# A change to a kernel

A Trainium2 kernel in Tile. Each change is traced through the code before it is run; then its result is given, and at the end why.

## The inputs

From the reference program:

~~~python
D_MODEL = 2048
BATCH = 1
SEQ = 128
DEPTH = 1
DEC_BATCH = 1
DEC_SEQ = 512
PAST_LEN = 128
GRID_W = 64
H_A = 16
HEAD_A = 64
W_A = H_A * HEAD_A
H_B = 16
W_B = 1024
BLK_B = W_B // H_B
CONV_W = 4
CONV_PAD_L = 2
CONV_PAD_R = CONV_W - 1 - CONV_PAD_L
LORA_DEC = 96
LORA_ICLR = 96
LORA_VRES = 64
LRU_C = 8.0
RMS_EPS = 1e-6
GN_EPS = 64e-5
N_IN = 4 * W_A + 2 * W_B + 2 * D_MODEL
SPLITS = (W_A, 2 * W_A, 3 * W_A, 4 * W_A, 4 * W_A + W_B, 4 * W_A + 2 * W_B, 4 * W_A + 2 * W_B + D_MODEL)
kernel_name = 'bidir_rwkv7_rglru_prefix_diffusion_step'
_drawn_inputs = setup_inputs
def setup_inputs(seed: int = 0) -> dict:
    key = jax.random.key(seed)
    ks = iter(jax.random.split(key, 48))
    L, D = DEPTH, D_MODEL
    def nrm(shape, s):
        return jax.random.normal(next(ks), shape, jnp.float32) * s
    def uni(shape, lo, hi):
        return jax.random.uniform(next(ks), shape, jnp.float32, lo, hi)
    inp = {}
    inp['x_prompt'] = nrm((BATCH, SEQ, D), 1.0)
    inp['x_sample'] = nrm((DEC_BATCH, DEC_SEQ, D), 1.0)
    inp['c'] = nrm((DEC_BATCH, D), 1.0)
    inp['state_rwkv'] = nrm((DEC_BATCH, L, 2, H_A, HEAD_A, HEAD_A), 0.5)
    inp['state_lru'] = nrm((DEC_BATCH, L, 2, W_B), 0.5)
    inp['c_ctx'] = nrm((D,), 1.0)
    inp['norm_g'] = 1.0 + nrm((L, D), 0.1)
    inp['ada_w'] = nrm((L, D, 3 * D), 0.5 * D ** -0.5)
    inp['ada_b'] = nrm((L, 3 * D), 0.02)
    inp['w_in'] = nrm((L, D, N_IN), D ** -0.5)
    inp['mu_rkv'] = uni((L, 3, W_A), 0.0, 1.0)
    inp['dec_w0'] = uni((L, 2, W_A), -3.0, 1.0)
    inp['dec_w1'] = nrm((L, 2, D, LORA_DEC), D ** -0.5)
    inp['dec_w2'] = nrm((L, 2, LORA_DEC, W_A), 0.5 * LORA_DEC ** -0.5)
    inp['iclr_w0'] = nrm((L, 2, W_A), 0.5)
    inp['iclr_w1'] = nrm((L, 2, D, LORA_ICLR), D ** -0.5)
    inp['iclr_w2'] = nrm((L, 2, LORA_ICLR, W_A), 0.5 * LORA_ICLR ** -0.5)
    inp['vres_w0'] = nrm((L - 1, W_A), 0.5)
    inp['vres_w1'] = nrm((L - 1, D, LORA_VRES), D ** -0.5)
    inp['vres_w2'] = nrm((L - 1, LORA_VRES, W_A), 0.5 * LORA_VRES ** -0.5)
    inp['k_k'] = 0.85 + nrm((L, W_A), 0.05)
    inp['k_a'] = 1.0 + nrm((L, W_A), 0.05)
    inp['r_k'] = nrm((L, H_A, HEAD_A), 0.1)
    inp['lnx_g'] = 1.0 + nrm((L, W_A), 0.1)
    inp['lnx_b'] = nrm((L, W_A), 0.02)
    inp['w_out_a'] = nrm((L, W_A, D), W_A ** -0.5)
    inp['conv_w'] = nrm((L, CONV_W, W_B), CONV_W ** -0.5)
    inp['conv_b'] = nrm((L, W_B), 0.02)
    inp['gr_w'] = nrm((L, 2, H_B, BLK_B, BLK_B), BLK_B ** -0.5)
    inp['gr_b'] = nrm((L, 2, W_B), 0.02)
    inp['gi_w'] = nrm((L, 2, H_B, BLK_B, BLK_B), BLK_B ** -0.5)
    inp['gi_b'] = nrm((L, 2, W_B), 0.02)
    a_root = uni((L, 2, W_B), 0.9, 0.999) ** (1.0 / LRU_C)
    inp['lru_lambda'] = jnp.log(a_root) - jnp.log1p(-a_root)
    inp['w_out_b'] = nrm((L, W_B, D), W_B ** -0.5)
    inp['w_out'] = nrm((L, D, D), D ** -0.5)
    inp['final_g'] = 1.0 + nrm((D,), 0.1)
    return inp
def setup_inputs(seed=0):
    import zlib
    import numpy as np
    out = dict(_drawn_inputs(seed))
    spreads = {}
    factors = {'state_rwkv': 6.058,
     'lnx_g': 5.235,
     'lnx_b': 29.386,
     'gr_b': 8.0,
     'gi_b': 7.472,
     'state_lru': 2.947}
    for name, (base, spread) in spreads.items():
        noise = np.random.default_rng([zlib.crc32(name.encode()), seed]).standard_normal(out[name].shape)
        drawn = base * np.exp(spread * noise) if base else spread * noise
        out[name] = __import__('jax').numpy.asarray(drawn.astype(out[name].dtype))
    for name, factor in factors.items():
        out[name] = (out[name] * factor).astype(out[name].dtype)
    return out
~~~

## The kernel

This version passes the check below. Parts that the changes do not touch are left out, as marked.

~~~python
from contextlib import ExitStack
import math
import numpy as np
import concourse.bass as bass
import concourse.tile as tile
from concourse import mybir
from concourse._compat import with_exitstack
F32 = mybir.dt.float32
F32R = mybir.dt.float32r
AF = mybir.ActivationFunctionType
ALU = mybir.AluOpType
PSUM = bass.MemoryType.PSUM
DRAM = bass.MemoryType.DRAM
P = 128
D = 2048
KT = D // P
WA = 1024
NT = WA // P
TS = 512
TP = 128
T = TS + TP
HT = T // 2
CH = 64
NC = T // CH
LR = 96
SLOT = 660
RMS_EPS = 1e-6
GN_EPS = 64e-5
DECAY = math.exp(-0.5)
PAR = ["mu0", "mu1", "mu2", "k_k", "k_a", "r_k", "lnx_g", "lnx_b", "cw0", "cw1", "cw2", "cw3", "conv_b",
       "dw0", "dw1", "iw0", "iw1", "grb0", "grb1", "gib0", "gib1", "lam0", "lam1", "h00", "h01"]
NPAR = len(PAR)
C_ID, C_ONE, C_BLK, C_MSK, C_SEL, C_SCAN = 0, 128, 256, 384, 640, 642
C_END = C_SCAN + T
HB = CH // 2
NB = 4 * NC
def _consts():
    c = np.zeros((P, C_END), np.float32)
    p = np.arange(P)
    j = (p % CH)[:, None]
    t = np.arange(CH)[None, :]
    c[:, C_ID:C_ID + P] = np.eye(P)
    c[:, C_ONE:C_ONE + P] = 1.0
    c[:, C_BLK:C_BLK + P] = (p[:, None] // CH == p[None, :] // CH)
    c[:, C_MSK:C_MSK + 256] = np.concatenate([j < t, j <= t, j > t, j >= t], 1)
    c[:, C_SEL:C_SEL + 2] = p[:, None] % 32 == np.arange(2)[None, :]
    c[:, C_SCAN:C_SCAN + T] = np.arange(T)[None, :] % CH != 0
    return c
# ... lines 49 to 53 left out
    def wtiles(w, m):
        k, n = w.shape
        return w.reshape(k // (8 * P), 8, P, n // m, m).transpose(3, 0, 2, 1, 4).reshape(n // m, k // (8 * P), P, 8 * m)
# ... lines 57 to 83 left out
OUTS = {"y_out": (KT, P, T), "s_out": (NT, P, 2, CH), "h_out": (P, 2, NT)}
@with_exitstack
def step_kernel(ctx: ExitStack, tc: tile.TileContext, xt, w_in, w_a, w_b, w_o, lw1, lw2, ada_w, ada_b, cond, gains,
                par, gw, s0, cst, y_out, s_out, h_out):
    nc = tc.nc
    V, S, G, PE = nc.vector, nc.scalar, nc.gpsimd, nc.tensor
    ctx.enter_context(tc.manual_schedule())
    keep = ctx.enter_context(tc.tile_pool(name="keep", bufs=1))
    wpool = ctx.enter_context(tc.tile_pool(name="wpool", bufs=3))
    dram = ctx.enter_context(tc.tile_pool(name="dram", bufs=1, space=DRAM))
    pp = ctx.enter_context(tc.tile_pool(name="pp", bufs=2, space=PSUM))
    pr = ctx.enter_context(tc.tile_pool(name="pr", bufs=4, space=PSUM))
    def ps2():
        return pp.tile([P, 2, 512], F32, tag="pj", name="pj")
    def ps1():
        return pr.tile([P, 512], F32, tag="rw", name="rw")
    c = keep.tile([P, C_END], F32, name="c")
    nc.sync.dma_start(c, cst)
    ident, ones, blk = c[:, C_ID:C_ID + P], c[:, C_ONE:C_ONE + P], c[:, C_BLK:C_BLK + P]
    sel = c[:, C_SEL:C_SEL + 2]
    smask = c[:, C_SCAN:C_SCAN + T]
    pt = keep.tile([P, NPAR, NT], F32, name="pt")
    gn = keep.tile([P, 2, KT], F32, name="gn")
    adb = keep.tile([P, 3, KT], F32, name="adb")
    mod = keep.tile([P, 3, KT, 2], F32, name="mod")
    hfin = keep.tile([P, 2, NT], F32, name="hfin")
    epsr = keep.tile([P, 2], F32, name="epsr")
    dv = keep.tile([P, 19, NT], F32, name="dv")
    sp4 = keep.tile([P, 2, NT], F32, name="sp4")
    sp4n = keep.tile([P, 2, NT], F32, name="sp4n")
    def pc(name, i):
        k = PAR.index(name)
        return pt[:, k, i:i + 1]
    def dc(k, i):
        return dv[:, k, i:i + 1]
    def derive(pool):
# ... lines 120 to 127 left out
        t0, t1, t2 = (pool.tile([P, 2, NT], F32, name=f"t{k}") for k in range(3))
# ... lines 129 to 138 left out
        V.tensor_tensor(t2, t2, t0, ALU.mult)
        V.tensor_scalar(t1, lam, -4.0, 0.0, ALU.mult, ALU.max)
        V.tensor_scalar(t2, t2, 8.0, None, ALU.mult)
        V.tensor_tensor(sp4, t1, t2, ALU.add)
        V.tensor_scalar(sp4n, sp4, -1.0, None, ALU.mult)
    side, waiting = [], []
    pace = [0.0, 1.0]
    def later(n, fn):
        waiting.append([n, fn])
    def advance():
        for w in waiting:
            w[0] -= 1
        for w in [w for w in waiting if w[0] <= 0]:
            waiting.remove(w)
            w[1]()
    def tick():
        advance()
        pace[0] += pace[1]
        while pace[0] >= 1.0:
            pace[0] -= 1.0
            while side:
                try:
                    next(side[0])
                    break
                except StopIteration:
                    side.pop(0)
    def drain():
        while side:
            try:
                next(side[0])
            except StopIteration:
                side.pop(0)
            advance()
        while waiting:
            advance()
    stream = []
    def add(ap, nk):
        r = []
        for h in range(nk // 8):
            for q in range(2):
                stream.append((ap[h], q))
                r.append(len(stream) - 1)
        return r
# ... lines 182 to 187 left out
    M_AFTER = 2
    hosts, nm = [], 0
    for i in range(NT):
        n = 3 if i < NT - 1 else 2 * KT - nm - M_AFTER
        seq = [("m", nm + k) for k in range(n)]
        nm += n
        if i < NT - 1:
            seq += [("r", i + 1), ("k", i + 1), ("v", i + 1)]
        seq += [("ga", i)]
        hosts.append(seq)
    off = {"r": 0, "k": NT, "v": 2 * NT, "ga": 3 * NT, "m": 6 * NT}
    order = [(q, 0) for q in "rkv"] + [h for s in hosts for h in s] + [("m", 2 * KT - M_AFTER + k) for k in range(M_AFTER)]
    for n, i in order:
        jobs[n, i] = add(w_in[off[n] + i], 16)
# ... lines 202 to 208 left out
    def fetch(j):
        while pos[0] < min(j, len(stream)):
            ap, q = stream[pos[0]]
            if q == 0:
                r = wpool.tile([P, 8 * P], F32, tag="wr", name="wr")
                nc.sync.dma_start(r, ap)
                raws[pos[0]] = raws[pos[0] + 1] = r
            pos[0] += 1
    def split(j):
        while pos[1] < min(j, len(stream)):
            k = pos[1]
            r = raws.pop(k)[:, 4 * P * stream[k][1]:4 * P * (stream[k][1] + 1)]
            h = wpool.tile([P, 4 * P], F32R, tag="wh", name="wh")
            lo = wpool.tile([P, 4 * P], F32R, tag="wl", name="wl")
            S.activation(h, r, AF.Copy)
            V.tensor_tensor(lo, r, h.bitcast(F32), ALU.subtract)
            parts[k] = (h, lo)
            pos[1] += 1
    def piece(j, xs, hs, k0, nk, ticks=True):
        fetch(j + 6)
        split(j + 3)
        h, lo = parts.pop(j)
        for q in range(4):
            k = k0 + q
            xh, xl = xs[k]
            wh, wl = h[:, q * P:(q + 1) * P], lo[:, q * P:(q + 1) * P]
            for a, (w, x) in enumerate(((wh, xh), (wh, xl), (wl, xh))):
                for s in range(2):
                    PE.matmul(hs[s][:, :HT], w, x[:, s * HT:(s + 1) * HT],
                              start=(k == 0 and a == 0), stop=(k == nk - 1 and a == 2))
            if ticks and q % 2:
                tick()
    def product(key, xs):
        js = jobs[key]
        ps = ps2()
        for n, j in enumerate(js):
            piece(j, xs, [ps[:, 0], ps[:, 1]], 4 * n, 4 * len(js))
        return ps
    def halves(t):
        return t[:, :T].rearrange("p (a b) -> p a b", a=2)
    def chunks(t, n=CH):
        return t[:, :T].rearrange("p (c n) -> p c n", n=n)
    xs = []
    for k in range(KT):
        xs.append((keep.tile([P, T], F32R, name=f"xh{k}"), keep.tile([P, T], F32R, name=f"xl{k}")))
    mstack = ExitStack()
    sc = mstack.enter_context(tc.tile_pool(name="cpool", bufs=1)).tile([P, KT, 32], F32, name="sc")
    def modulation(third, n, pool, bufs, ps):
        pm = ps()
        for g in range(4):
            wt = pool.tile([P, 4, 512], F32, tag="adaw", name="adaw", bufs=bufs)
            nc.sync.dma_start(wt, ada_w[third, n, g].rearrange("p (q c) -> p q c", q=4))
            yield
            for q in range(4):
                PE.matmul(pm[32 * q:32 * q + 32, :], sc[:, 4 * g + q], wt[:, q], start=(g == 0), stop=(g == 3),
                          skip_group_check=True, tile_position=(0, 32 * q))
        ms = pool.tile([P, 512], F32, tag="ms", name="ms", bufs=2)
        S.activation(ms, pm, AF.Copy)
        yield
        pq = ps()
        for b in range(4):
            PE.matmul(pq[:, 2 * b:2 * b + 2], ms[:, P * b:P * (b + 1)], sel, start=True, stop=True)
        bias = adb[:, third, 4 * n:4 * n + 4].unsqueeze(2).to_broadcast([P, 4, 2])
        V.tensor_tensor(mod[:, third, 4 * n:4 * n + 4], pq[:, 0:8].rearrange("p (b s) -> p b s", s=2), bias, ALU.add)
    hid_raw = []
    with tc.tile_pool(name="start", bufs=1) as st:
        ct = st.tile([P, KT, 2], F32, name="ct")
        nc.sync.dma_start(ct, cond)
        xr = st.tile([P, KT, T], F32, name="xr")
# ... lines 278 to 286 left out
        for k in range(KT):
            sq = st.tile([P, T], F32, tag="sq", name="sq", bufs=2)
# ... lines 289 to 291 left out
        rstd = st.tile([P, T], F32, name="rstd")
# ... lines 293 to 297 left out
        derive(st)
        acc = [ps2(), ps2(), None]
        acc = [[a[:, 0], a[:, 1]] for a in acc[:2]]
        acc.append([ps1(), ps1()])
        for n in range(4):
            fetch(6 * (n // 2) + 6)
            for third in range(2):
                for _ in modulation(third, n, st, 3, ps1):
                    pass
            kn = slice(4 * n, 4 * n + 4)
            V.tensor_scalar(mod[:, 1, kn], mod[:, 1, kn], 1.0, None, ALU.add)
            V.tensor_tensor(mod[:, 1, kn], mod[:, 1, kn], gn[:, 0, kn].unsqueeze(2).to_broadcast([P, 4, 2]), ALU.mult)
# ... lines 310 to 317 left out
    thl = [[dram.tile([P, T], F32, name=f"thl{i}_{w}") for w in range(4)] for i in range(NT)]
    yad = [dram.tile([P, T], F32, name=f"yad{i}") for i in range(NT)]
    ybd = [dram.tile([P, T], F32, name=f"ybd{i}") for i in range(NT)]
    thm = [dram.tile([P, T], F32, name=f"thm{i}") for i in range(2 * KT)]
    early = {}
    with tc.tile_pool(name="lru", bufs=1) as lp:
        def slot(name):
            return lp.tile([P, SLOT], F32, tag="ls", name=name, bufs=20)
        w2 = lp.tile([LR, 4, WA], F32, name="w2")
# ... lines 327 to 343 left out
        def lora(i):
            for w in range(4):
                th = slot("th")
                for s in range(2):
                    p_ = ps1()
                    PE.matmul(p_[:, :HT], w2[:, w, i * P:(i + 1) * P], hid[w][:LR, s * HT:(s + 1) * HT],
                              start=True, stop=True)
                    S.activation(th[:, s * HT:(s + 1) * HT], p_[:, :HT], AF.Tanh, scale=0.5, bias=dc(9 + w, i))
                later(2, lambda w=w, th=th: nc.sync.dma_start(thl[i][w], th[:, :T]))
                yield
        def lru(i, xb, sg):
            o1 = TS + 3
            gwt = lp.tile([P, 4, P], F32, tag="gwt", name="gwt", bufs=2)
# ... lines 357 to 411 left out
        def gates():
            for n in range(4):
                yield from modulation(2, n, lp, 2, ps1)
                yield
        pace[1] = 1.2
        for i in range(NT):
            side.append(lora(i))
            xb = slot("xb")
            o1 = TS + 3
            G.memset(xb[:, 0:2], 0.0)
# ... lines 422 to 430 left out
            V.scalar_tensor_tensor(halves(sg), halves(sg), 1.0, ps[:, :, :HT], ALU.add, ALU.mult)
            side.append(lru(i, xb, sg))
            if i == 1:
                side.append(gates())
        pace[1] = 2.0
        early["r"] = product(("r", 0), xs)
        drain()
        nc.sync.dma_start(h_out, hfin)
    mstack.close()
    mpool = ctx.enter_context(tc.tile_pool(name="mpool", bufs=1))
    scr = [[[dram.tile([4, NC, HB, HB], F32, name=f"scr{i}_{d}_{w}") for w in range(3)] for d in range(2)]
           for i in range(2)]
    with tc.tile_pool(name="rwkv", bufs=1) as rp:
        def slot(name):
            return rp.tile([P, SLOT], F32, tag="rs", name=name, bufs=11)
        def mixed(q, i):
            ps = early.pop("rkv"[q], None) if i == 0 else None
            if ps is None:
                ps = product(("rkv"[q], i), xs)
            z = slot("z")
            zr = z[:, :528].rearrange("p (r n) -> p r n", n=66)
            zp = z[:, 528:658]
            G.memset(zr[:, :, 0:1], 0.0)
            G.memset(zr[:, :, 65:66], 0.0)
            G.memset(zp[:, 0:1], 0.0)
            G.memset(zp[:, 129:130], 0.0)
            S.activation(zr[:, 0:5, 1:65], ps[:, 0, :HT].rearrange("p (r n) -> p r n", n=64), AF.Copy)
            S.activation(zr[:, 5:8, 1:65], ps[:, 1, :192].rearrange("p (r n) -> p r n", n=64), AF.Copy)
            S.activation(zp[:, 1:129], ps[:, 1, 192:HT], AF.Copy)
            o = slot("rkv"[q])
            S.activation(halves(o), ps[:, :, :HT], AF.Copy, scale=dc(q, i))
            s = slot("sh")
            sv = chunks(s)
            V.tensor_tensor(sv[:, 0:8], zr[:, :, 0:64], zr[:, :, 2:66], ALU.add)
            V.tensor_tensor(sv[:, 1:8], sv[:, 1:8], zr[:, 0:7, 1:65], ALU.add)
            V.tensor_tensor(sv[:, 0:7], sv[:, 0:7], zr[:, 1:8, 1:65], ALU.add)
            V.tensor_tensor(s[:, TS:T], zp[:, 0:128], zp[:, 2:130], ALU.add)
            V.scalar_tensor_tensor(o[:, :TS], s[:, :TS], dc(3 + q, i), o[:, :TS], ALU.mult, ALU.add)
            V.scalar_tensor_tensor(o[:, TS:T], s[:, TS:T], dc(6 + q, i), o[:, TS:T], ALU.mult, ALU.add)
            return o
        gate_a = {}
        mask = [c[:, C_MSK + P * d:C_MSK + P * (d + 1)].rearrange("p (a t) -> p a t", a=2) for d in range(2)]
        qm = [rp.tile([P, NC, CH], F32, name=f"qm{d}") for d in range(2)]
        xn, xi = (rp.tile([P, HB, HB], F32, name=n) for n in ("xn", "xi"))
        for t in (*qm, xn, xi):
            G.memset(t, 0.0)
        NV = 64 + NB
        def hd(e):
            return slice(CH * e, CH * e + CH)
        def rwkv(i, r, k, v):
            th = []
            def load(d):
                for w in (d, 2 + d):
                    t = slot("th")
                    nc.sync.dma_start(t[:, :T], thl[i][w])
                    th.append(t)
            load(0)
            nk = slot("nk")
            V.tensor_scalar(nk[:, :T], k[:, :T], dc(18, i), None, ALU.mult)
            q = slot("q")
            S.activation(q[:, :T], nk[:, :T], AF.Square)
            yield
            yield
            pq = [ps1(), ps1()]
            for s in range(2):
                PE.matmul(pq[s][:, :HT], blk, q[:, s * HT:(s + 1) * HT], start=True, stop=True)
            for s in range(2):
                S.activation(q[:, s * HT:(s + 1) * HT], pq[s][:, :HT], AF.Sqrt)
            pcs = rp.tile([P, 8, 4], F32, tag="pcs", name="pcs", bufs=1)
            vc = rp.tile([P, NC, CH], F32, tag="vc", name="vc", bufs=1)
            st4s = [rp.tile([P, NC, 2, 2, CH], F32, tag=f"st4{d}", name="st4") for d in range(2)]
            rbs = [rp.tile([P, NC, CH], F32, tag=f"rb{d}", name="rb") for d in range(2)]
            toks = [rp.tile([P, NC, 2, CH], F32, tag=f"tok{d}", name="tok") for d in range(2)]
            ats = [None, None]
            bks = [None, None]
            kd_ = [None, None]
            kds = [None]
            def decay(d):
                t = th[2 * d]
                V.tensor_scalar(t[:, :T], t[:, :T], 1.0, None, ALU.add)
                cum = slot("cum")
                ca, cb = cum[:, :T], t[:, :T]
                if d:
                    ca, cb = ca[:, ::-1], cb[:, ::-1]
                V.tensor_tensor_scan(ca, smask, cb, 0.0, ALU.mult, ALU.add)
                th[2 * d] = cum
            def powers(d):
                cum = th[2 * d]
                pw = slot("pw")
                pv_ = pw[:, :NC * 65].rearrange("p (c n) -> p c n", n=65)
                pin = pv_[:, :, 1:65] if d == 0 else pv_[:, :, 0:64]
                pex = pv_[:, :, 0:64] if d == 0 else pv_[:, :, 1:65]
                G.memset(pv_[:, :, 0:1] if d == 0 else pv_[:, :, 64:65], 1.0)
                S.activation(pin, chunks(cum), AF.Exp, scale=-0.5 * DECAY)
                S.activation(cum[:, :T], cum[:, :T], AF.Exp, scale=0.5 * DECAY)
                pe_ = pv_[:, :, 64] if d == 0 else pv_[:, :, 0]
                if d == 0:
                    G.tensor_copy(pcs[:, :, 0], pe_[:, 0:8])
                    G.tensor_copy(pcs[:, 0:2, 2], pe_[:, 8:10])
                else:
                    G.tensor_copy(pcs[:, :, 1], pe_[:, 7::-1])
                    G.tensor_copy(pcs[:, 0:2, 3], pe_[:, 9:7:-1])
                return pin, pex
            def keys(d):
                t = th[2 * d + 1]
                kd = slot("kd")
                V.tensor_scalar(kd[:, :T], t[:, :T], 1.0, dc(17, i), ALU.subtract, ALU.mult)
                V.scalar_tensor_tensor(kd[:, :T], kd[:, :T], 1.0, k[:, :T], ALU.add, ALU.mult)
                V.scalar_tensor_tensor(t[:, :T], t[:, :T], 1.0, nk[:, :T], ALU.add, ALU.mult)
                kd_[d] = kd
            def over(d, e):
                if e == 0:
                    bks[d] = rp.tile([P, NC, 2, CH], F32, tag="bk", name="bk", bufs=1)
                sl, cum = hd(e), th[2 * d]
                V.scalar_tensor_tensor(bks[d][sl, :, e], chunks(th[2 * d + 1])[sl], -0.5, chunks(cum)[sl], ALU.mult,
                                       ALU.mult)
                V.tensor_tensor(bks[d][sl, :, 1 - e], chunks(kd_[d])[sl], chunks(cum)[sl], ALU.mult)
            def decayed(d, e, pin, pex):
                sl = hd(e)
                V.tensor_tensor(st4s[d][sl, :, e, 0], chunks(nk)[sl], pex[sl], ALU.mult)
                V.tensor_tensor(st4s[d][sl, :, e, 1], chunks(r)[sl], pin[sl], ALU.mult)
            def pairs(d, n0):
                nn = min(4, NC - n0)
                st4, bk = st4s[d], bks[d]
                pa, pb = ps1(), ps1()
                for n in range(n0, n0 + nn):
                    x = P * (n - n0)
                    for e in range(2):
                        sl, so = hd(e), hd(1 - e)
                        rhs = st4[sl, n, e].rearrange("p a t -> p (a t)")
                        PE.matmul(pa[sl, x:x + P], bk[sl, n, e], rhs, start=True, stop=True)
                        PE.matmul(pb[so, x:x + P], bk[sl, n, 1 - e], rhs, start=True, stop=True)
                m = nn * P
                mb = mask[d].unsqueeze(1).to_broadcast([P, nn, 2, CH])
                pav = pa[:, :m].rearrange("p (c a t) -> p c a t", a=2, t=CH)
                V.tensor_tensor(chunks(ats[d])[:, n0:n0 + nn], pav[:, :, 0], mb[:, :, 0], ALU.mult)
                V.tensor_tensor(rbs[d][:, n0:n0 + nn], pav[:, :, 1], mb[:, :, 1], ALU.mult)
                for e in range(2):
                    so = hd(1 - e)
                    V.tensor_tensor(st4[so, n0:n0 + nn, e],
                                    pb[so, :m].rearrange("p (c a t) -> p c a t", a=2, t=CH), mb[so], ALU.mult)
            def turned(d, n0):
                pt_ = [ps1(), ps1()]
                for n in range(n0, n0 + 5):
                    for e in range(2):
                        y = CH * (n - n0)
                        PE.transpose(pt_[e][:, y:y + CH], bks[d][hd(e), n].rearrange("p a t -> p (a t)"),
                                     ident[hd(e), hd(e)])
                for e in range(2):
                    S.activation(toks[d][:, n0:n0 + 5, e], pt_[e][:, :HT].rearrange("p (c t) -> p c t", t=CH), AF.Copy)
            decay(0)
            yield
            pv = [ps1(), ps1()]
            for n in range(NC):
                o = pv[n // 5]
                x = CH * (n % 5)
                for e in range(2):
                    PE.matmul(o[hd(1 - e), x:x + CH], v[hd(e), n * CH:(n + 1) * CH], ident[hd(e), hd(e)], start=True,
                              stop=True)
            for s in range(2):
                S.activation(vc[:, 5 * s:5 * s + 5], pv[s][:, :HT].rearrange("p (c n) -> p c n", n=CH), AF.Copy)
            pin, pex = powers(0)
            V.tensor_scalar(q[:, :T], q[:, :T], 1e-12, None, ALU.max)
            V.reciprocal(q[:, :T], q[:, :T])
            yield
            V.tensor_tensor(nk[:, :T], nk[:, :T], q[:, :T], ALU.mult)
            yield
            keys(0)
            yield
            decayed(0, 0, pin, pex)
            decayed(0, 1, pin, pex)
            load(1)
            yield
            over(0, 0)
            over(0, 1)
            kds[0] = kd_[0]
            yield
            sa = scr[i % 2]
            for d in range(2):
                ats[d] = slot("at")
                pairs(d, 0)
                if d == 0:
                    decay(1)
                yield
                turned(d, 0)
                if d == 0:
                    pin, pex = powers(1)
                yield
                pairs(d, 4)
                if d == 0:
                    keys(1)
                yield
                turned(d, 5)
                if d == 0:
                    decayed(1, 0, pin, pex)
                yield
                pairs(d, 8)
                if d == 0:
                    decayed(1, 1, pin, pex)
                yield
                def send(d=d):
                    for e in range(2):
                        for b in range(2):
                            p0 = CH * e + HB * b
                            nc.sync.dma_start(sa[d][0][2 * e + b].rearrange("n r c -> r n c"),
                                              chunks(ats[d])[p0:p0 + HB, :, HB * b:HB * (b + 1)])
                later(1, send)
                if d == 0:
                    over(1, 0)
                    over(1, 1)
                    V.tensor_tensor(kds[0][:, :T], kds[0][:, :T], kd_[1][:, :T], ALU.add)
                    V.scalar_tensor_tensor(kds[0][:, :T], kds[0][:, :T], pc("r_k", i), r[:, :T], ALU.mult, ALU.mult)
                    yield
                    yield
            yield
            nc.sync.dma_start(xn[0:NB], sa[0][0].rearrange("g n r c -> (g n) r c"))
            nc.sync.dma_start(xi[64:NV], sa[1][0].rearrange("g n r c -> (g n) r c"))
            yield
            yield
            S.activation(xn[64:NV], xi[64:NV].rearrange("p t j -> p j t"), AF.Copy)
            S.activation(xi[0:NV], xn[0:NV].rearrange("p j t -> p t j"), AF.Copy)
            yield
            for j in range(1, HB - 1):
                m = HB - 1 - j
                t = rp.tile([P, 240], F32, tag="tmp", name="tmp", bufs=1)[:NV, :m * j].rearrange("p (t s) -> p t s", s=j)
                V.tensor_tensor(t, xn[:NV, j, j + 1:].unsqueeze(2).to_broadcast([NV, m, j]),
                                xi[:NV, j, :j].unsqueeze(1).to_broadcast([NV, m, j]), ALU.mult)
                V.tensor_tensor(xi[:NV, j + 1:, :j], xi[:NV, j + 1:, :j], t, ALU.add)
                if j % 5 == 0:
                    yield
            G.memset(xi[:NV].rearrange("p t s -> p (t s)")[:, ::HB + 1], 1.0)
            S.activation(xn[:NV], xi[:NV].rearrange("p t s -> p s t"), AF.Copy)
            yield
            for d in range(2):
# ... lines 665 to 710 left out
            sc_ = rp.tile([P, 4, CH], F32, tag="sc", name="sc_", bufs=2)
            nc.sync.dma_start(sc_[:, 0:2], s0[i])
            G.memset(sc_[:, 2:4], 0.0)
            def values(s):
                svt = rp.tile([P, 4, 2, CH], F32, tag="sv", name="svt", bufs=2)
                for e in range(2):
                    G.tensor_copy(svt[hd(1 - e), 0, e], vc[hd(1 - e), s])
                    G.tensor_copy(svt[hd(1 - e), 1, e], vc[hd(1 - e), 7 - s])
                    if s < 2:
                        G.tensor_copy(svt[hd(1 - e), 2, e], vc[hd(1 - e), 8 + s])
                        G.tensor_copy(svt[hd(1 - e), 3, e], vc[hd(1 - e), 9 - s])
                return svt
# ... lines 723 to 726 left out
            for s in range(8):
# ... lines 728 to 734 left out
                for x in range(np_):
                    for e in range(2):
                        PE.matmul(py[hd(e), x * CH:(x + 1) * CH], svt[:, x, e], st4s[x % 2][:, ch[x], e, 1],
                                  start=(x == 0), stop=False, skip_group_check=True)
                xt_ = rp.tile([P, 4, CH], F32, tag="xt", name="xt_", bufs=2)
                S.activation(xt_[:, :np_], px[:, :np_ * CH].rearrange("p (a n) -> p a n", n=CH), AF.Copy)
                if s < 7:
                    svn = values(s + 1)
# ... lines 743 to 765 left out
                if s < 7:
                    so_ = rp.tile([P, 4, CH], F32, tag="sc", name="sc_", bufs=2)
# ... lines 768 to 786 left out
                elif s == 1:
                    V.tensor_tensor(yc[:, 9:7:-1], yc[:, 9:7:-1], pys[:, 2:4], ALU.add)
                yield
            yield
            pm, pb = [ps1(), ps1()], [ps1(), ps1()]
            for s in range(2):
                PE.matmul(pm[s][:, :HT], blk, ysum[:, s * HT:(s + 1) * HT], start=True, stop=True)
                PE.matmul(pb[s][:, :HT], blk, kds[0][:, s * HT:(s + 1) * HT], start=True, stop=True)
            sq = slot("gsq")
            for s in range(2):
                h = slice(s * HT, (s + 1) * HT)
                V.scalar_tensor_tensor(ysum[:, h], pm[s][:, :HT], -1.0 / CH, ysum[:, h], ALU.mult, ALU.add)
                V.tensor_tensor(v[:, h], v[:, h], pb[s][:, :HT], ALU.mult)
            S.activation(sq[:, :T], ysum[:, :T], AF.Square)
            yield
            yield
            pm = [ps1(), ps1()]
            for s in range(2):
                PE.matmul(pm[s][:, :HT], blk, sq[:, s * HT:(s + 1) * HT], start=True, stop=True)
            for s in range(2):
                S.activation(sq[:, s * HT:(s + 1) * HT], pm[s][:, :HT], AF.Sqrt, scale=1.0 / CH, bias=epsr[:, 1:2])
            yield
            V.reciprocal(sq[:, :T], sq[:, :T])
            yield
            V.scalar_tensor_tensor(ysum[:, :T], ysum[:, :T], pc("lnx_g", i), sq[:, :T], ALU.mult, ALU.mult)
            V.scalar_tensor_tensor(ysum[:, :T], ysum[:, :T], pc("lnx_b", i), v[:, :T], ALU.add, ALU.add)
            while i not in gate_a:
                yield
            ga = gate_a.pop(i)
            V.scalar_tensor_tensor(ysum[:, :T], ysum[:, :T], 0.5, ga[:, :T], ALU.mult, ALU.mult)
            later(2, lambda: nc.sync.dma_start(yad[i], ysum[:, :T]))
        def merge_gate(j):
            ps = product(("m", j), xs)
            t = mpool.tile([P, T], F32, tag="g", name="g")
            S.activation(halves(t), ps[:, :, :HT], AF.Tanh, scale=0.5)
            later(2, lambda: nc.sync.dma_start(thm[j], t))
        pace[:] = [0.0, 1.25]
        rkv = {q: mixed(n, 0) for n, q in enumerate("rkv")}
        for i in range(NT):
            side.append(rwkv(i, rkv["r"], rkv["k"], rkv["v"]))
            nxt = {}
            for n, j in hosts[i]:
                if n in "rkv":
                    nxt[n] = mixed("rkv".index(n), j)
                elif n == "m":
                    merge_gate(j)
                else:
                    ps = product((n, j), xs)
                    t = slot("ga")
# ... lines 836 to 840 left out
    with tc.tile_pool(name="outp", bufs=1) as op:
        ab_ = {}
        def branches():
            for n, src in (("b", ybd), ("a", yad)):
                for i in range(NT):
                    t = op.tile([P, T], F32, tag="yr", name="yr", bufs=4)
                    nc.sync.dma_start(t, src[i])
                    h, lo = op.tile([P, T], F32R, name=f"y{n}h{i}"), op.tile([P, T], F32R, name=f"y{n}l{i}")
                    S.activation(h, t, AF.Copy)
                    V.tensor_tensor(lo, t, h.bitcast(F32), ALU.subtract)
                    ab_[n, i] = (h, lo)
                    yield
        pace[:] = [0.0, 1.0]
        side.append(branches())
        for k in range(M_AFTER):
            merge_gate(2 * KT - M_AFTER + k)
        drain()
        for n in range(KT):
            ta, tb = (op.tile([P, T], F32, tag="yr", name="thx", bufs=4) for _ in range(2))
# ... lines 860 to 869 left out
    with tc.tile_pool(name="fin", bufs=1) as fp:
        gh = fp.tile([P, KT, 2], F32, name="gh")
        V.tensor_scalar(gh, mod[:, 2], 0.5, None, ALU.mult)
        out = []
        acc = fp.tile([P, T], F32, name="acc")
        for n in range(KT):
            o = fp.tile([P, T], F32, name=f"o{n}")
# ... lines 877 to 883 left out
            else:
                t = fp.tile([P, T], F32, tag="fsq", name="fsq", bufs=2)
# ... lines 886 to 891 left out
        rs = fp.tile([P, T], F32, name="rs")
# ... lines 893 to 897 left out
def kernel(**inputs):
# ... lines 899 to 902 left out
    args = {k: nc.dram_tensor(k, a.shape, mybir.dt.from_np(a.dtype), kind="ExternalInput").ap()
            for k, a in arrays.items()}
    args.update({k: nc.dram_tensor(k, s, F32, kind="ExternalOutput").ap() for k, s in OUTS.items()})
# ... lines 906 to 914 left out
~~~

## The check

Each version is built for the chip and then run in the instruction-level simulator with its race detector on. The run must end, and the outputs must be finite and agree with the reference within bounds. A version can fail by a data race, a semaphore race, a deadlock, NaN or inf, wrong values, a read of memory that it has not written, or a refusal by the build. The simulator fills memory that was never written with NaN and refuses most reads of bytes that still belong to an earlier tile. Tile gives a tile its slot at its first write; tiles of one tag take their slots in the order in which the code first writes them, while other ready work may be reordered; a deadlock over slots is found when the kernel is built.

## Change 1, to the kernel above

~~~diff
--- before.py
+++ after.py
@@ -23,6 +23,7 @@
 CH = 64
 NC = T // CH
 LR = 96
+PACE = 0.55
 SLOT = 660
 RMS_EPS = 1e-6
 GN_EPS = 64e-5
@@ -141,7 +142,7 @@
         V.tensor_scalar(t2, t2, 8.0, None, ALU.mult)
         V.tensor_tensor(sp4, t1, t2, ALU.add)
         V.tensor_scalar(sp4n, sp4, -1.0, None, ALU.mult)
-    side, waiting = [], []
+    side, back, waiting = [], [], []
     pace = [0.0, 1.0]
     def later(n, fn):
         waiting.append([n, fn])
@@ -151,24 +152,25 @@
         for w in [w for w in waiting if w[0] <= 0]:
             waiting.remove(w)
             w[1]()
+    def step(queue):
+        while queue:
+            try:
+                next(queue[0])
+                return
+            except StopIteration:
+                queue.pop(0)
     def tick():
-        advance()
         pace[0] += pace[1]
         while pace[0] >= 1.0:
             pace[0] -= 1.0
-            while side:
-                try:
-                    next(side[0])
-                    break
-                except StopIteration:
-                    side.pop(0)
+            advance()
+            step(side)
+            step(back)
     def drain():
-        while side:
-            try:
-                next(side[0])
-            except StopIteration:
-                side.pop(0)
+        while side or back:
             advance()
+            step(side)
+            step(back)
         while waiting:
             advance()
     stream = []
@@ -193,7 +195,7 @@
         nm += n
         if i < NT - 1:
             seq += [("r", i + 1), ("k", i + 1), ("v", i + 1)]
-        seq += [("ga", i)]
+        seq.append(("ga", i))
         hosts.append(seq)
     off = {"r": 0, "k": NT, "v": 2 * NT, "ga": 3 * NT, "m": 6 * NT}
     order = [(q, 0) for q in "rkv"] + [h for s in hosts for h in s] + [("m", 2 * KT - M_AFTER + k) for k in range(M_AFTER)]
@@ -210,7 +212,7 @@
         while pos[0] < min(j, len(stream)):
             ap, q = stream[pos[0]]
             if q == 0:
-                r = wpool.tile([P, 8 * P], F32, tag="wr", name="wr")
+                r = wpool.tile([P, 8 * P], F32, tag="wr", name="wr", bufs=2)
                 nc.sync.dma_start(r, ap)
                 raws[pos[0]] = raws[pos[0] + 1] = r
             pos[0] += 1
@@ -225,7 +227,7 @@
             parts[k] = (h, lo)
             pos[1] += 1
     def piece(j, xs, hs, k0, nk, ticks=True):
-        fetch(j + 6)
+        fetch(j + 4)
         split(j + 3)
         h, lo = parts.pop(j)
         for q in range(4):
@@ -236,7 +238,7 @@
                 for s in range(2):
                     PE.matmul(hs[s][:, :HT], w, x[:, s * HT:(s + 1) * HT],
                               start=(k == 0 and a == 0), stop=(k == nk - 1 and a == 2))
-            if ticks and q % 2:
+            if ticks:
                 tick()
     def product(key, xs):
         js = jobs[key]
@@ -300,7 +302,7 @@
         acc = [[a[:, 0], a[:, 1]] for a in acc[:2]]
         acc.append([ps1(), ps1()])
         for n in range(4):
-            fetch(6 * (n // 2) + 6)
+            fetch(4)
             for third in range(2):
                 for _ in modulation(third, n, st, 3, ps1):
                     pass
@@ -413,7 +415,7 @@
             for n in range(4):
                 yield from modulation(2, n, lp, 2, ps1)
                 yield
-        pace[1] = 1.2
+        pace[1] = 0.6
         for i in range(NT):
             side.append(lora(i))
             xb = slot("xb")
@@ -432,7 +434,7 @@
             side.append(lru(i, xb, sg))
             if i == 1:
                 side.append(gates())
-        pace[1] = 2.0
+        pace[1] = 1.0
         early["r"] = product(("r", 0), xs)
         drain()
         nc.sync.dma_start(h_out, hfin)
@@ -442,7 +444,7 @@
            for i in range(2)]
     with tc.tile_pool(name="rwkv", bufs=1) as rp:
         def slot(name):
-            return rp.tile([P, SLOT], F32, tag="rs", name=name, bufs=11)
+            return rp.tile([P, SLOT], F32, tag="rs", name=name, bufs=13)
         def mixed(q, i):
             ps = early.pop("rkv"[q], None) if i == 0 else None
             if ps is None:
@@ -477,14 +479,24 @@
         NV = 64 + NB
         def hd(e):
             return slice(CH * e, CH * e + CH)
-        def rwkv(i, r, k, v):
+        ready = {}
+        def load(i, d):
             th = []
-            def load(d):
-                for w in (d, 2 + d):
-                    t = slot("th")
-                    nc.sync.dma_start(t[:, :T], thl[i][w])
-                    th.append(t)
-            load(0)
+            for w in (d, 2 + d):
+                t = slot("th")
+                nc.sync.dma_start(t[:, :T], thl[i][w])
+                th.append(t)
+            return th
+        def cumulate(t, d):
+            V.tensor_scalar(t[:, :T], t[:, :T], 1.0, None, ALU.add)
+            cum = slot("cum")
+            ca, cb = cum[:, :T], t[:, :T]
+            if d:
+                ca, cb = ca[:, ::-1], cb[:, ::-1]
+            V.tensor_tensor_scan(ca, smask, cb, 0.0, ALU.mult, ALU.add)
+            return cum
+        def normed(i, k):
+            th = load(i, 0)
             nk = slot("nk")
             V.tensor_scalar(nk[:, :T], k[:, :T], dc(18, i), None, ALU.mult)
             q = slot("q")
@@ -496,6 +508,20 @@
                 PE.matmul(pq[s][:, :HT], blk, q[:, s * HT:(s + 1) * HT], start=True, stop=True)
             for s in range(2):
                 S.activation(q[:, s * HT:(s + 1) * HT], pq[s][:, :HT], AF.Sqrt)
+            yield
+            th[0] = cumulate(th[0], 0)
+            yield
+            V.tensor_scalar(q[:, :T], q[:, :T], 1e-12, None, ALU.max)
+            for s in range(2):
+                h = slice(s * HT, (s + 1) * HT)
+                V.reciprocal(q[:, h], q[:, h])
+                yield
+            V.tensor_tensor(nk[:, :T], nk[:, :T], q[:, :T], ALU.mult)
+            ready[i] = (nk, th)
+        def rwkv(i, r, k, v):
+            while i not in ready:
+                yield
+            nk, th = ready.pop(i)
             pcs = rp.tile([P, 8, 4], F32, tag="pcs", name="pcs", bufs=1)
             vc = rp.tile([P, NC, CH], F32, tag="vc", name="vc", bufs=1)
             st4s = [rp.tile([P, NC, 2, 2, CH], F32, tag=f"st4{d}", name="st4") for d in range(2)]
@@ -505,15 +531,6 @@
             bks = [None, None]
             kd_ = [None, None]
             kds = [None]
-            def decay(d):
-                t = th[2 * d]
-                V.tensor_scalar(t[:, :T], t[:, :T], 1.0, None, ALU.add)
-                cum = slot("cum")
-                ca, cb = cum[:, :T], t[:, :T]
-                if d:
-                    ca, cb = ca[:, ::-1], cb[:, ::-1]
-                V.tensor_tensor_scan(ca, smask, cb, 0.0, ALU.mult, ALU.add)
-                th[2 * d] = cum
             def powers(d):
                 cum = th[2 * d]
                 pw = slot("pw")
@@ -536,8 +553,10 @@
                 kd = slot("kd")
                 V.tensor_scalar(kd[:, :T], t[:, :T], 1.0, dc(17, i), ALU.subtract, ALU.mult)
                 V.scalar_tensor_tensor(kd[:, :T], kd[:, :T], 1.0, k[:, :T], ALU.add, ALU.mult)
+                kd_[d] = kd
+            def rates(d):
+                t = th[2 * d + 1]
                 V.scalar_tensor_tensor(t[:, :T], t[:, :T], 1.0, nk[:, :T], ALU.add, ALU.mult)
-                kd_[d] = kd
             def over(d, e):
                 if e == 0:
                     bks[d] = rp.tile([P, NC, 2, CH], F32, tag="bk", name="bk", bufs=1)
@@ -549,23 +568,25 @@
                 sl = hd(e)
                 V.tensor_tensor(st4s[d][sl, :, e, 0], chunks(nk)[sl], pex[sl], ALU.mult)
                 V.tensor_tensor(st4s[d][sl, :, e, 1], chunks(r)[sl], pin[sl], ALU.mult)
-            def pairs(d, n0):
+            def pairs(d, n0, first, second):
                 nn = min(4, NC - n0)
                 st4, bk = st4s[d], bks[d]
-                pa, pb = ps1(), ps1()
+                pa, pb = ps1() if first else None, ps1() if second else None
                 for n in range(n0, n0 + nn):
                     x = P * (n - n0)
                     for e in range(2):
-                        sl, so = hd(e), hd(1 - e)
-                        rhs = st4[sl, n, e].rearrange("p a t -> p (a t)")
-                        PE.matmul(pa[sl, x:x + P], bk[sl, n, e], rhs, start=True, stop=True)
-                        PE.matmul(pb[so, x:x + P], bk[sl, n, 1 - e], rhs, start=True, stop=True)
+                        rhs = st4[hd(e), n, e].rearrange("p a t -> p (a t)")
+                        if first:
+                            PE.matmul(pa[hd(e), x:x + P], bk[hd(e), n, e], rhs, start=True, stop=True)
+                        if second:
+                            PE.matmul(pb[hd(1 - e), x:x + P], bk[hd(e), n, 1 - e], rhs, start=True, stop=True)
                 m = nn * P
                 mb = mask[d].unsqueeze(1).to_broadcast([P, nn, 2, CH])
-                pav = pa[:, :m].rearrange("p (c a t) -> p c a t", a=2, t=CH)
-                V.tensor_tensor(chunks(ats[d])[:, n0:n0 + nn], pav[:, :, 0], mb[:, :, 0], ALU.mult)
-                V.tensor_tensor(rbs[d][:, n0:n0 + nn], pav[:, :, 1], mb[:, :, 1], ALU.mult)
-                for e in range(2):
+                if first:
+                    pav = pa[:, :m].rearrange("p (c a t) -> p c a t", a=2, t=CH)
+                    V.tensor_tensor(chunks(ats[d])[:, n0:n0 + nn], pav[:, :, 0], mb[:, :, 0], ALU.mult)
+                    V.tensor_tensor(rbs[d][:, n0:n0 + nn], pav[:, :, 1], mb[:, :, 1], ALU.mult)
+                for e in range(2 if second else 0):
                     so = hd(1 - e)
                     V.tensor_tensor(st4[so, n0:n0 + nn, e],
                                     pb[so, :m].rearrange("p (c a t) -> p c a t", a=2, t=CH), mb[so], ALU.mult)
@@ -578,7 +599,15 @@
                                      ident[hd(e), hd(e)])
                 for e in range(2):
                     S.activation(toks[d][:, n0:n0 + 5, e], pt_[e][:, :HT].rearrange("p (c t) -> p c t", t=CH), AF.Copy)
-            decay(0)
+            def send(d):
+                for e in range(2):
+                    for b in range(2):
+                        p0 = CH * e + HB * b
+                        nc.sync.dma_start(sa[d][0][2 * e + b].rearrange("n r c -> r n c"),
+                                          chunks(ats[d])[p0:p0 + HB, :, HB * b:HB * (b + 1)])
+            sa = scr[i % 2]
+            pin, pex = powers(0)
+            keys(0)
             yield
             pv = [ps1(), ps1()]
             for n in range(NC):
@@ -589,74 +618,66 @@
                               stop=True)
             for s in range(2):
                 S.activation(vc[:, 5 * s:5 * s + 5], pv[s][:, :HT].rearrange("p (c n) -> p c n", n=CH), AF.Copy)
-            pin, pex = powers(0)
-            V.tensor_scalar(q[:, :T], q[:, :T], 1e-12, None, ALU.max)
-            V.reciprocal(q[:, :T], q[:, :T])
-            yield
-            V.tensor_tensor(nk[:, :T], nk[:, :T], q[:, :T], ALU.mult)
-            yield
-            keys(0)
-            yield
+            rates(0)
             decayed(0, 0, pin, pex)
+            yield
             decayed(0, 1, pin, pex)
-            load(1)
             yield
             over(0, 0)
             over(0, 1)
             kds[0] = kd_[0]
-            yield
-            sa = scr[i % 2]
-            for d in range(2):
-                ats[d] = slot("at")
-                pairs(d, 0)
-                if d == 0:
-                    decay(1)
-                yield
-                turned(d, 0)
-                if d == 0:
-                    pin, pex = powers(1)
-                yield
-                pairs(d, 4)
-                if d == 0:
-                    keys(1)
-                yield
-                turned(d, 5)
-                if d == 0:
-                    decayed(1, 0, pin, pex)
-                yield
-                pairs(d, 8)
-                if d == 0:
-                    decayed(1, 1, pin, pex)
-                yield
-                def send(d=d):
-                    for e in range(2):
-                        for b in range(2):
-                            p0 = CH * e + HB * b
-                            nc.sync.dma_start(sa[d][0][2 * e + b].rearrange("n r c -> r n c"),
-                                              chunks(ats[d])[p0:p0 + HB, :, HB * b:HB * (b + 1)])
-                later(1, send)
-                if d == 0:
-                    over(1, 0)
-                    over(1, 1)
-                    V.tensor_tensor(kds[0][:, :T], kds[0][:, :T], kd_[1][:, :T], ALU.add)
-                    V.scalar_tensor_tensor(kds[0][:, :T], kds[0][:, :T], pc("r_k", i), r[:, :T], ALU.mult, ALU.mult)
-                    yield
-                    yield
-            yield
+            th += load(i, 1)
+            yield
+            ats[0] = slot("at")
+            pairs(0, 0, True, True)
+            yield
+            turned(0, 0)
+            th[2] = cumulate(th[2], 1)
+            yield
+            pairs(0, 4, True, True)
+            pin, pex = powers(1)
+            yield
+            turned(0, 5)
+            keys(1)
+            yield
+            pairs(0, 8, True, True)
+            rates(1)
+            yield
+            later(1, lambda: send(0))
+            decayed(1, 0, pin, pex)
+            yield
+            decayed(1, 1, pin, pex)
+            yield
+            over(1, 0)
+            over(1, 1)
             nc.sync.dma_start(xn[0:NB], sa[0][0].rearrange("g n r c -> (g n) r c"))
+            yield
+            ats[1] = slot("at")
+            for n0 in (0, 4, 8):
+                pairs(1, n0, True, False)
+                yield
+            send(1)
+            V.tensor_tensor(kds[0][:, :T], kds[0][:, :T], kd_[1][:, :T], ALU.add)
+            V.scalar_tensor_tensor(kds[0][:, :T], kds[0][:, :T], pc("r_k", i), r[:, :T], ALU.mult, ALU.mult)
+            yield
             nc.sync.dma_start(xi[64:NV], sa[1][0].rearrange("g n r c -> (g n) r c"))
-            yield
+            pairs(1, 0, False, True)
+            yield
+            turned(1, 0)
             yield
             S.activation(xn[64:NV], xi[64:NV].rearrange("p t j -> p j t"), AF.Copy)
             S.activation(xi[0:NV], xn[0:NV].rearrange("p j t -> p t j"), AF.Copy)
             yield
+            rest = [lambda: turned(1, 5), lambda: pairs(1, 4, False, True), lambda: pairs(1, 8, False, True)]
             for j in range(1, HB - 1):
                 m = HB - 1 - j
                 t = rp.tile([P, 240], F32, tag="tmp", name="tmp", bufs=1)[:NV, :m * j].rearrange("p (t s) -> p t s", s=j)
                 V.tensor_tensor(t, xn[:NV, j, j + 1:].unsqueeze(2).to_broadcast([NV, m, j]),
                                 xi[:NV, j, :j].unsqueeze(1).to_broadcast([NV, m, j]), ALU.mult)
                 V.tensor_tensor(xi[:NV, j + 1:, :j], xi[:NV, j + 1:, :j], t, ALU.add)
-                if j % 5 == 0:
+                if j % 3 == 0:
+                    if rest and j % 6 == 3:
+                        rest.pop(0)()
                     yield
             G.memset(xi[:NV].rearrange("p t s -> p (t s)")[:, ::HB + 1], 1.0)
             S.activation(xn[:NV], xi[:NV].rearrange("p t s -> p s t"), AF.Copy)
@@ -736,7 +757,7 @@
                     for e in range(2):
                         PE.matmul(py[hd(e), x * CH:(x + 1) * CH], svt[:, x, e], st4s[x % 2][:, ch[x], e, 1],
                                   start=(x == 0), stop=False, skip_group_check=True)
-                xt_ = rp.tile([P, 4, CH], F32, tag="xt", name="xt_", bufs=2)
+                xt_ = rp.tile([P, 4, CH], F32, tag="xt", name="xt_", bufs=1)
                 S.activation(xt_[:, :np_], px[:, :np_ * CH].rearrange("p (a n) -> p a n", n=CH), AF.Copy)
                 if s < 7:
                     svn = values(s + 1)
@@ -787,11 +808,12 @@
                 elif s == 1:
                     V.tensor_tensor(yc[:, 9:7:-1], yc[:, 9:7:-1], pys[:, 2:4], ALU.add)
                 yield
-            yield
+            back.append(norm(i, ysum, kds[0], v))
+        def norm(i, ysum, kds, v):
             pm, pb = [ps1(), ps1()], [ps1(), ps1()]
             for s in range(2):
                 PE.matmul(pm[s][:, :HT], blk, ysum[:, s * HT:(s + 1) * HT], start=True, stop=True)
-                PE.matmul(pb[s][:, :HT], blk, kds[0][:, s * HT:(s + 1) * HT], start=True, stop=True)
+                PE.matmul(pb[s][:, :HT], blk, kds[:, s * HT:(s + 1) * HT], start=True, stop=True)
             sq = slot("gsq")
             for s in range(2):
                 h = slice(s * HT, (s + 1) * HT)
@@ -799,15 +821,16 @@
                 V.tensor_tensor(v[:, h], v[:, h], pb[s][:, :HT], ALU.mult)
             S.activation(sq[:, :T], ysum[:, :T], AF.Square)
             yield
-            yield
             pm = [ps1(), ps1()]
             for s in range(2):
                 PE.matmul(pm[s][:, :HT], blk, sq[:, s * HT:(s + 1) * HT], start=True, stop=True)
             for s in range(2):
                 S.activation(sq[:, s * HT:(s + 1) * HT], pm[s][:, :HT], AF.Sqrt, scale=1.0 / CH, bias=epsr[:, 1:2])
             yield
-            V.reciprocal(sq[:, :T], sq[:, :T])
-            yield
+            for s in range(2):
+                h = slice(s * HT, (s + 1) * HT)
+                V.reciprocal(sq[:, h], sq[:, h])
+                yield
             V.scalar_tensor_tensor(ysum[:, :T], ysum[:, :T], pc("lnx_g", i), sq[:, :T], ALU.mult, ALU.mult)
             V.scalar_tensor_tensor(ysum[:, :T], ysum[:, :T], pc("lnx_b", i), v[:, :T], ALU.add, ALU.add)
             while i not in gate_a:
@@ -820,14 +843,20 @@
             t = mpool.tile([P, T], F32, tag="g", name="g")
             S.activation(halves(t), ps[:, :, :HT], AF.Tanh, scale=0.5)
             later(2, lambda: nc.sync.dma_start(thm[j], t))
-        pace[:] = [0.0, 1.25]
-        rkv = {q: mixed(n, 0) for n, q in enumerate("rkv")}
+        pace[:] = [0.0, PACE]
+        rkv = {}
+        for n, q in enumerate("rkv"):
+            rkv[q] = mixed(n, 0)
+            if q == "k":
+                back.append(normed(0, rkv[q]))
         for i in range(NT):
             side.append(rwkv(i, rkv["r"], rkv["k"], rkv["v"]))
             nxt = {}
             for n, j in hosts[i]:
                 if n in "rkv":
                     nxt[n] = mixed("rkv".index(n), j)
+                    if n == "k":
+                        back.append(normed(j, nxt[n]))
                 elif n == "m":
                     merge_gate(j)
                 else:
@@ -850,7 +879,7 @@
                     V.tensor_tensor(lo, t, h.bitcast(F32), ALU.subtract)
                     ab_[n, i] = (h, lo)
                     yield
-        pace[:] = [0.0, 1.0]
+        pace[:] = [0.0, 0.5]
         side.append(branches())
         for k in range(M_AFTER):
             merge_gate(2 * KT - M_AFTER + k)
~~~

### Trace

1. Hunks, in order.
- `PACE = 0.55`; new `back` queue and `step`; `tick` now calls `advance` once per paced step.
- `seq.append`: same list.
- Tag `wr` goes from 3 slots to 2; `fetch(j + 4)`; a tick after every `q`; the start phase calls `fetch(4)`.
- LRU paces are halved.
- Tag `rs` goes from 11 slots to 13.
- `load`, `cumulate`, `normed` leave `rwkv` (tags `rs`, `rw`; handed over through `ready`).
- `keys` is split into `keys` and `rates`; `pairs` gets `first`/`second` (`rw` banks, `st4`, `rb`, `at`).
- The `rwkv` body is reordered: `send`, `xn`, `xi`, the `rest` list.
- Tag `xt` goes from 2 slots to 1; the tail becomes `norm` on `back`; reciprocals run in halves.
- `normed` is queued after each `k`; output pace is 0.5.

2. Does `wr` need a third slot? `fetch(4)` writes the raws of entries (0,1) and (2,3), and repeats do nothing. Piece 0 splits entries 0 to 2, finishing raw (0,1). Piece 1 calls `fetch(5)` and writes raw (4,5) while only (2,3) is live. For odd j, raw (j+3) is written when splitting has reached j+1, so (j+1,j+2) is the one other live raw. For even j, `pos[0]` only moves across a `q == 1` entry. `split(j + 3)` stays below `fetch(j + 4)`, so `raws.pop` finds its key, and `min(j, len(stream))` bounds the last trip. Two slots are enough.

3. Pacing. A product has 16 ticks: 9.6 steps at 0.6 (8 × 1.2 before), and 8.8 at `PACE`. `later(2, ...thm[j], t)` fires two steps after `merge_gate`, and the single `g` slot is next written 8.8 steps later. In the output phase that gap is 8 steps. `drain` still ends with `while waiting`. The body of `lru` and lines 836 to 840 are left out.

4. Can the generators block each other? `rwkv(i)` yields until `ready[i]`, and `normed(i)` needs seven steps on `back`. `norm(i)` may sit in front of it yielding on `gate_a`, but `("ga", i)` is produced by the main loop, which waits on neither queue. `tick` and `drain` step both queues, so the trace ends.

5. Indices of `th`. `load(i, 0)` gives w = 0, 2; `th += load(i, 1)` appends w = 1, 3. So `th[2 * d]` and `th[2 * d + 1]` mean what they meant. `keys(d)` reads `t` before `rates(d)` overwrites it, for both d. `ready[i] = (nk, th)` follows the multiply by the reciprocal, so `rates` and `decayed` see the normalised `nk`. The halves 0:320 and 320:640 cover T = 640.

6. Is scratch read before `send` writes it? `later(1, lambda: send(0))` is set at step s, `advance` runs it at the start of s+1, and the load of `xn[0:NB]` is traced at s+2. By then `pairs(0, 0/4/8)` have written chunks 0:4, 4:8, 8:10 of `ats[0]`. `send(1)` follows the three `pairs(1, n0, True, False)` and precedes the `xi[64:NV]` load (64:104). `scr` is a set of pool tiles, so Tile draws the store-to-load wait. `sa` is bound before either call.

7. Split `pairs`. The matmuls read `st4[hd(e), n, e]`; the second part writes `st4[hd(1 - e), ..., e]`, the other 64 partitions, so delaying it leaves the `rhs` intact. `rest` pops at j = 3, 9, 15 (`j % 6 == 3`), which empties all three before the loop ends at j = 30. The single `bk` slot: `over(1, 0)` follows `turned(0, 5)` and `pairs(0, 8)`, and the next head's `over(0, 0)` follows `rest`.

8. New TensorE neighbours. With one part only, e = 0 and e = 1 write the same bank back to back from different row tiles. In `pa`, e = 0 writes partitions 0:64 and e = 1 writes 64:128; `pb` swaps them. The Trainium skill, "PSUM — Partial Sum Buffer", quotes a vendor warning for row tiles sharing a bank, and places the measured collision at one bank × quadrant. These quadrants differ. Every matmul has `start=True, stop=True`, so cleared written-bits spoil no sum.

9. Tag `rw`, 4 slots, now shared by two queues. `normed` takes two banks and `norm` four, each read out before the next `yield`. When `norm` starts, `rwkv(i)` has ended, and the printed opening steps of `rwkv(i+1)` hold no bank across a yield. `normed` needs one free bank at a time, since the Sqrt of `pq[0]` frees a slot for `pq[1]`. Whether lines 665 to 786 hold all four across a yield is left out.

10. Tag `rs`, 13 slots, counted at the handover. `rwkv(i+1)` step 1 holds r, k, v, nk, cum, th[1], pw, kd: 8. With ysum, kds, v, ga of head i this is 12. `norm` frees kds in its matmuls and writes gsq: 12. Step 4 has freed pw, cum and th[1] and loads two: 11. Step 5 adds `at`: 12, then `norm` frees v, gsq, ga. Steps 6 to 8 peak near 10. Late in a head, `normed` holds r, k, two th, nk, q, cum (7) beside v, kds, ysum: 10. The `v` mix holds r, k, nk, th, cum, z, o, sh (8) plus those three: 11. Slots taken in the left-out lines come on top. The printed yields of `rwkv` number 30 against 7 × 8.8 = 61.6 steps per head; the rest are left out, so any lag cannot be counted.

11. SBUF bytes per partition, padded to 32. keep: 5152 + 800 + 128 + 192 + 384 + 64 + 32 + 608 + 64 + 64 + 81920 = 89408. wpool: 8192 + 12288 = 20480. mpool: 2560. rp: rs 13 × 2656 = 34528, qm 5120, xn and xi 8192, pcs 128, vc 2560, st4 20480, rb 5120, tok 10240, bk 5120, tmp 960, sc 2048, sv 4096, xt 1024, giving 99616. Total 212064. The Trainium skill, "SBUF — State Buffer", gives about 208 KiB usable, 212992 bytes. The net change is +5312 − 4096 − 1024 = +192, leaving under 1 KiB for tiles that are left out.

12. `xt` with one slot. Trip s writes `xt_` once, so trip s+1 needs only that the readers of trip s be traced earlier; those readers are in lines 743 to 765, left out. No new operand form appears: every moved instruction keeps its engine and memory.

13. Weighing. The printed lines show no certain fault. Possible ones, in the order met: space, with 192 bytes more against a margin under 1 KiB; then a slot deadlock on `rs`, where the printed count peaks at 12 of 13, or on `rw`. The riskiest new access is the early load of `xn[0:NB]` from scratch, closed by `later(1, lambda: send(0))` firing one step ahead of it. The version is expected to pass.

Verdict before the run: it passes the check (chance of passing: 62 in 100).

### Result

The version passed the check.

## Why change 1 passed

A near version deadlocked:

~~~text
DeadlockException: Deadlock detected!
Tile wr_270 (needed by I-271, InstDMACopy from kernel.py::218) is waiting for a slot of tag 'wr' (without tag= or offset=, a tile's tag is its name) of pool 'wpool' (bufs=2); all of that tag's slots are held by wr_266, wr_268.
If the tiles on a line above must be live at the same time, raise bufs= for their tag or give some of them another tag.
  line 939, in kernel: with tile.TileContext(nc) as tc:
~~~

From that version to this one:

~~~diff
--- before.py
+++ after.py
@@ -192,12 +192,10 @@
     for i in range(NT):
         n = 3 if i < NT - 1 else 2 * KT - nm - M_AFTER
-        seq = [("ga", i - 1)] if i else []
-        seq += [("m", nm + k) for k in range(2)]
+        seq = [("m", nm + k) for k in range(n)]
+        nm += n
         if i < NT - 1:
             seq += [("r", i + 1), ("k", i + 1), ("v", i + 1)]
-        seq += [("m", nm + k) for k in range(2, n)]
-        nm += n
+        seq.append(("ga", i))
         hosts.append(seq)
-    hosts[-1].append(("ga", NT - 1))
     off = {"r": 0, "k": NT, "v": 2 * NT, "ga": 3 * NT, "m": 6 * NT}
     order = [(q, 0) for q in "rkv"] + [h for s in hosts for h in s] + [("m", 2 * KT - M_AFTER + k) for k in range(M_AFTER)]
@@ -305,5 +303,5 @@
         acc.append([ps1(), ps1()])
         for n in range(4):
-            fetch(6 * (n // 2) + 6)
+            fetch(4)
             for third in range(2):
                 for _ in modulation(third, n, st, 3, ps1):
@@ -625,9 +623,9 @@
             yield
             decayed(0, 1, pin, pex)
-            th += load(i, 1)
             yield
             over(0, 0)
             over(0, 1)
             kds[0] = kd_[0]
+            th += load(i, 1)
             yield
             ats[0] = slot("at")
@@ -813,5 +811,4 @@
             back.append(norm(i, ysum, kds[0], v))
         def norm(i, ysum, kds, v):
-            yield
             pm, pb = [ps1(), ps1()], [ps1(), ps1()]
             for s in range(2):
@@ -824,5 +821,4 @@
                 V.tensor_tensor(v[:, h], v[:, h], pb[s][:, :HT], ALU.mult)
             S.activation(sq[:, :T], ysum[:, :T], AF.Square)
-            yield
             yield
             pm = [ps1(), ps1()]
~~~

The easiest place to break was tag `wr`, cut to `bufs=2`. The deciding rule comes from the message: tiles of one tag that must be live together each need a slot. `fetch` writes one `wr` tile per even stream entry, and its slot returns once `split` has read both halves.

The near version kept `fetch(6 * (n // 2) + 6)`. At n = 0 that is `fetch(6)`, which covers entries 0, 2 and 4: three tiles with no `split` between them. This fits `wr_270` waiting while `wr_266` and `wr_268` hold both slots. The message does not name the rest of the cycle. Likely the blocked load stands on `nc.sync` ahead of the `adaw` loads of `modulation`, whose results come before the first `split` in the left-out lines. Tile found this while building, so no program existed.

That same line stands in the kernel before the change, where the pool's `bufs=3` held all three tiles. This version replaces it with `fetch(4)`, which writes two tiles. In `piece`, `fetch(j + 4)` with `split(j + 3)` keeps the count at two: for odd j, entry j+3 is loaded while only the tile of entries j+1 and j+2 is unfinished.

The trace in hindsight. Step 2 decided it, by counting `wr` tiles under `fetch(4)` and `fetch(j + 4)`; step 13 then named the `xn` load as riskiest, not this.

Step 4: "`norm(i)` may sit in front of it" is false; `norm(i)` is queued after `rwkv(i)`, which needs `normed(i)`, so only an earlier head's `norm` can. Step 10: "printed yields of `rwkv` number 30" is false; the `range(8)` loop adds 8, giving 38.

Steps 2, 3, 4, 9, 10, 11 and 12 rested partly on left-out lines. The pass settles SBUF space and the `rs`, `rw` and `xt` slots. Step 8's two row tiles in one bank are not run on a chip.

To carry over. When a change lowers `bufs` for a prefetched tag under `tc.manual_schedule()`, find every call site that prefetches, start-up loops included, and count the tiles written before the first reader is traced; that count must not exceed the new slot count where the work ahead of that reader needs a load written later on the same queue.
